# A change to a kernel

A Trainium2 kernel in Tile. Each change is traced through the code before it is run; then its result is given, and at the end why.

## The inputs

From the reference program:

~~~python
D_MODEL = 1024
BATCH = 1
SEQ = 1024
DEPTH = 1
N_MEM = 256
D_MIX = D_MODEL
RET_WIDTH = D_MIX // 2
RET_HEADS = 4
RET_HEAD_DIM = RET_WIDTH // RET_HEADS
POOL_WIDTH = D_MIX - RET_WIDTH
POOL_WINDOWS = (2, 4, 8, 16)
POOL_GROUP = POOL_WIDTH // len(POOL_WINDOWS)
IN_COLS = 4 * RET_WIDTH + POOL_WIDTH
CHUNK = 128
ROPE_BASE = 10000.0
XA_HEADS = 4
XA_HEAD_DIM = D_MODEL // XA_HEADS
D_FF = ((8 * D_MODEL // 3 + 255) // 256) * 256
CONV_WIDTH = 3
EPS = 1e-6
DEPTH_2 = 2
N_A_LAYERS = DEPTH_2 // 2
N_B_LAYERS = DEPTH_2 - N_A_LAYERS
HEAD_DIM = 128
GDN_HEADS = D_MODEL // HEAD_DIM
GDN_DK = HEAD_DIM
GDN_DV = HEAD_DIM
GDN_WIDTH = GDN_HEADS * HEAD_DIM
CONV_K = 4
CHUNK_2 = 64
FOX_HEADS = D_MODEL // HEAD_DIM
FOX_WIDTH = FOX_HEADS * HEAD_DIM
Q_BLOCK = 128
_drawn_inputs = setup_inputs
def setup_inputs(seed=0):
    out = dict(first_inputs(seed))
    for name, value in second_inputs(seed + 1).items():
        if name != "x":
            out[name + "_2"] = value
    return out
def setup_inputs(seed=0):
    import zlib
    import numpy as np
    out = dict(_drawn_inputs(seed))
    spreads = {}
    factors = {'ret_gn_g': 5.262,
     'xa_norm_g': 8.0,
     'mem_norm_g': 8.0,
     'ffn_norm_g': 3.037,
     'ffn_conv_b': 6.038,
     'kv_k_norm_2': 3.038,
     'fox_q_norm_2': 4.098}
    for name, (base, spread) in spreads.items():
        noise = np.random.default_rng([zlib.crc32(name.encode()), seed]).standard_normal(out[name].shape)
        drawn = base * np.exp(spread * noise) if base else spread * noise
        out[name] = __import__('jax').numpy.asarray(drawn.astype(out[name].dtype))
    for name, factor in factors.items():
        out[name] = (out[name] * factor).astype(out[name].dtype)
    return out
~~~

## The kernel

This version passes the check below. Parts that the changes do not touch are left out, as marked.

~~~python
import heapq
from contextlib import ExitStack, nullcontext
import numpy as np
import concourse.bass as bass
import concourse.tile as tile
from concourse import mybir
from concourse._compat import with_exitstack
F32 = mybir.dt.float32
F32R = mybir.dt.float32r
I32 = mybir.dt.int32
AF = mybir.ActivationFunctionType
ALU = mybir.AluOpType
AX = mybir.AxisListType
PSUM = bass.MemoryType.PSUM
DRAM = bass.MemoryType.DRAM
EPS = 1e-6
S = 1024
D = 1024
NKT = 8
NTB = 8
D_FF = 2816
NFF = D_FF // 128
RET_GAMMA = [1.0 - 2.0 ** (-5.0 - h) for h in range(4)]
POOL_WINDOWS = (2, 4, 8, 16)
C_ID, C_STRICT, C_TRI, C_NEG, C_END = 0, 128, 256, 384, 512
# ... lines 26 to 47 left out
P1 = {}
_o = 0
for _n, _k in (("mix_norm_g", 8), ("ret_gn_g", 4), ("pool_scale", 4), ("xa_norm_g", 8), ("mem_norm_g", 8),
               ("ffn_norm_g", 8), ("final_norm_g", 8), ("gdn_pre_norm_2", 8), ("gdn_o_norm_2", 1),
               ("gdn_post_norm_2", 8), ("kv_norm_2", 8), ("kv_k_norm_2", 1), ("fox_pre_norm_2", 8),
               ("fox_q_norm_2", 1), ("ffn_conv_b", 44)):
    P1[_n] = (_o, _k)
    _o += _k
P1_COLS = _o
POOL_ORDER = (3, 2, 1, 0)
VZ = [("v", 0), ("z", 0), ("v", 1), ("v", 2), ("v", 3), ("z", 1), ("z", 2), ("z", 3)]
# ... lines 59 to 64 stand in the diff
        b.append((name, 0, 8, c0, 128, gain))
    for ft in range(8):
        full("xa_wkv", ft * 128)
    for cg in range(4):
        for half in range(2):
            b.append(("xa_wkv", half * 512, 4, 1024 + cg * 256, 256, None))
    for h in range(4):
        for part in (2, 3, 0, 1):
            full("w_in", part * 512 + h * 128)
    for g in POOL_ORDER:
        full("w_in", 2048 + g * 128)
# ... lines 76 to 81 stand in the diff
    for i, n in DOWN:
        for ft in range(8):
            b.append(("ffn_w_down", i * 128, n, ft * 128, 128, None))
    for h in range(8):
        for part in (1, 0):
            full("gdn_w_in_2", part * 1024 + h * 128)
    for part, h in VZ + [("v", h) for h in range(4, 8)] + [("z", h) for h in range(4, 8)]:
        full("gdn_w_in_2", (2048 if part == "v" else 3072) + h * 128)
    for r0 in (0, 512):
        for cb in range(4):
            b.append(("gdn_w_out_2", r0, 4, cb * 256, 256, None))
    for ft in range(8):
        full("gdn_w_out_2", ft * 128)
    fox = {"k": ("kv_w_2", 0, "kv_norm_2"), "v": ("kv_w_2", 1024, "kv_norm_2"),
           "q": ("fox_w_in_2", 0, "fox_pre_norm_2"), "z": ("fox_w_in_2", 1024, "fox_pre_norm_2")}
    heads = [(kind, h) for h in range(8) for kind, h in [(k, h) for k in "kvq"] + [("z", z) for z in Z_IN.get(h, ())]]
    for kind, h in heads + [("z", z) for z in Z_END]:
        name, c0, gain = fox[kind]
        full(name, c0 + h * 128, gain)
# ... lines 101 to 104 left out
def _layout(given):
# ... lines 106 to 114 left out
    out["w_blocks"] = np.stack([padded(block(*x[:5])) for x in _blocks()])
# ... lines 116 to 118 left out
    for name, (o, k) in P1.items():
# ... lines 120 to 129 left out
T = dict(xw=6, nr0=2, nrm=2, gq0=10, gat0=1, gat1=3, gk1=1, gk2=7, gq=6, gq2=1, gk0=1, b0s=12, b1s=13, b0=12, b1=10,
# ... lines 131 to 135 left out
def tile_block(ctx, tc, t, out, dbg=None, stop=99):
    nc = tc.nc
    dbg = dbg or {}
    def dump(name, src, sub=None):
        if name in dbg:
            dst = dbg[name] if sub is None else sub(dbg[name])
            nc.sync.dma_start(out=dst, in_=src)
    mm = nc.tensor.matmul
    const = ctx.enter_context(tc.tile_pool(name="const", bufs=1))
    wp = ctx.enter_context(tc.tile_pool(name="wp", bufs=1))
    ab = ctx.enter_context(tc.tile_pool(name="ab", bufs=1))
    tiny = ctx.enter_context(tc.tile_pool(name="tiny", bufs=1))
    dram = ctx.enter_context(tc.tile_pool(name="dram", bufs=1, space=DRAM))
# ... lines 149 to 151 left out
    def pg(shape=(128, 512)):
        return psg.tile(list(shape), F32, tag="g", name="g")
    def pm(shape=(128, 512), dt=F32):
        return psm.tile(list(shape), dt, tag="m", name="m")
    cst = const.tile([128, C_END], F32, name="cst")
    ident = cst[:, C_ID:C_STRICT]
# ... lines 158 to 164 left out
    def prm(name, k=0, n=1):
        o = P1[name][0] + k
        return par[:, 0, o:o + n]
# ... lines 168 to 175 left out
    wnext = [0, 0]
# ... lines 177 to 179 left out
    def wload(i):
        _, _, nk, _, ncols, gain = wq[i]
        pool, bufs = (p0, 4) if i < 16 else (wp, 2)
        raw = pool.tile([128, nk, ncols], F32, tag="wraw", name="wraw", bufs=bufs)
        with tc.issue_after(wdma[i - 1].ins) if 0 < i < 20 else nullcontext():
            wdma[i] = nc.sync.dma_start(out=raw, in_=t["w_blocks"][i][:, :nk * ncols].rearrange("p (k c) -> p k c", k=nk))
        hi, lo = [wp.tile([128, nk, ncols], F32R, tag=nm, name=nm, bufs=3) for nm in ("whi", "wlo")]
# ... lines 187 to 193 left out
    def few_load(name, n, gain=None):
        raw = wp.tile([128, 8, n], F32, tag="wraw", name="fraw", bufs=2)
        nc.sync.dma_start(out=raw, in_=t[name].rearrange("p (k c) -> p k c", k=8))
        pair = wp.tile([128, 8, 2, n], F32R, tag="wpair", name="wpair")
        wsplit(pair[:, :, 0], pair[:, :, 1], raw, 8, gain)
        return pair
    def wtake(held=0):
        i = wnext[0]
        wnext[0] += 1
        wahead(i + LOOK + 1 - held)
        return wready.pop(i)
    def wahead(n):
        while wnext[1] < min(n, len(wq)) and wq[wnext[1]][0] not in held_back:
            wload(wnext[1])
            wnext[1] += 1
    def gemm_ft(consume, nk=NKT, act=None, order=None):
        whi, wlo = wtake()
        hi, lo = act or (ahi, alo)
        ps = [pg(), pg()]
        order = order or range(nk)
        for kt in order:
            for hf in range(2):
                c = slice(hf * 512, (hf + 1) * 512)
                mm(ps[hf], whi[:, kt, :], hi[kt][:, c], start=(kt == order[0]), stop=False)
                mm(ps[hf], whi[:, kt, :], lo[kt][:, c], start=False, stop=False)
            for hf in range(2):
                c = slice(hf * 512, (hf + 1) * 512)
                mm(ps[hf], wlo[:, kt, :], hi[kt][:, c], start=False, stop=(kt == order[-1]))
        for hf in range(2):
            consume(hf, ps[hf])
    def half_ft(w, hf, consume):
        whi, wlo = w
        c = slice(hf * 512, (hf + 1) * 512)
        ps = pg()
        for kt in range(8):
            mm(ps, whi[:, kt], ahi[kt][:, c], start=(kt == 0), stop=False)
            mm(ps, whi[:, kt], alo[kt][:, c], start=False, stop=False)
            mm(ps, wlo[:, kt], ahi[kt][:, c], start=False, stop=(kt == 7))
        consume(hf, ps)
    def split(hi, lo, src, scale=None):
        if scale is None:
            a = nc.scalar.copy(hi, src)
            return a, nc.vector.tensor_sub(lo, src, hi.bitcast(F32))
        a = nc.scalar.activation(out=hi, in_=src, func=AF.Copy, scale=scale)
        return a, nc.vector.scalar_tensor_tensor(out=lo, in0=src, scalar=scale, in1=hi.bitcast(F32),
                                                 op0=ALU.mult, op1=ALU.subtract)
    def rsqrt(y, ss, scale, eps):
        p, n = y.shape
        x = tiny.tile([p, n], F32, tag="rs_x", name="rs_x", bufs=4)
        a = tiny.tile([p, n], F32, tag="rs_a", name="rs_a", bufs=4)
        v = nc.vector
        v.tensor_scalar(x, ss, scale, eps, op0=ALU.mult, op1=ALU.add)
        v.tensor_scalar(y.bitcast(I32), x.bitcast(I32), -0.5, float(0x5F3759DF), op0=ALU.mult, op1=ALU.add)
        for _ in range(3):
            v.tensor_tensor(a, y, y, op=ALU.mult)
            v.scalar_tensor_tensor(out=a, in0=a, scalar=-0.5, in1=x, op0=ALU.mult, op1=ALU.mult)
            v.scalar_tensor_tensor(out=y, in0=a, scalar=1.5, in1=y, op0=ALU.add, op1=ALU.mult)
    kt_d = dram.tile([128, 8, 256], F32, name="kt_d")
    v_d = dram.tile([128, 2, 1024], F32, name="v_d")
# ... lines 253 to 258 stand in the diff
    at_d = dram.tile([8, 128, 8, 128], F32, name="at_d")
    gv_d = dram.tile([8, 128, 8, 128], F32, name="gv_d")
    gz_d = dram.tile([8, 128, S], F32, name="gz_d")
    dg_d = dram.tile([8, 8, 4, 32, 32], F32, name="dg_d")
    fk_d = dram.tile([8, S], F32, name="fk_d")
    x5_d = dram.tile([8, 128, D], F32, name="x5_d")
    c_d = dram.tile([8, S], F32, name="c_d")
    fo_d = dram.tile([8, 128, S], F32, name="fo_d")
    xs_d = dram.tile([8, 8, 4, 32, 32], F32, name="xs_d")
    xt_d = dram.tile([8, 8, 4, 32, 32], F32, name="xt_d")
    def to_rows(col, dst, pool):
        n = col.shape[-1]
        ps = pm((n, 128))
        nc.tensor.transpose(ps, col, ident)
# ... lines 273 to 275 left out
    def token_sums(acc, n=8):
        ss = tiny.tile([128, 8], F32, tag="tsum", name="tsum", bufs=3)
        for a in range(0, n, 4):
            w = min(4, n - a)
            ps = pm((128, w, 128))
            for j in range(w):
                nc.tensor.transpose(ps[:, j], acc[:, (a + j) * 128:(a + j + 1) * 128], ident)
            nc.vector.tensor_reduce(out=ss[:, a:a + w], in_=ps, axis=AX.X, op=ALU.add)
        return ss[:, :n]
    def rope_tables(pool):
        nc.sync.dma_start(out=alog, in_=t["gdn_a_log_2"].to_broadcast([128, 8]))
        nc.sync.dma_start(out=dtb, in_=t["gdn_dt_bias_2"].to_broadcast([128, 8]))
        nc.sync.dma_start(out=fb, in_=t["kv_forget_bias_2"].unsqueeze(0).to_broadcast([128, 8]))
        posi = pool.tile([128, S], I32, tag="q", name="posi", bufs=2)
        nc.sync.dma_start(out=posi, in_=t["positions"].to_broadcast([128, S]))
# ... lines 291 to 309 left out
        nc.scalar.activation(out=sinx, in_=ang, func=AF.Sin, scale=rc[:, R_SIGN:R_SIGN + 1])
        nc.scalar.activation(out=cos, in_=red, func=AF.Sin, scale=-1.0, bias=halfpi)
    rtc = ctx.enter_context(ExitStack())
    rtp = rtc.enter_context(tc.tile_pool(name="rtp", bufs=1, side="right", reuse_waits="tile"))
# ... lines 314 to 318 left out
    with tc.tile_pool(name="p0", bufs=1, reuse_waits="tile") as p0:
# ... lines 320 to 326 left out
        def squares(acc, src, first, n):
# ... lines 328 to 330 left out
            sq = p0.tile([128, n], F32, tag=f"sq{n}", name="sq", bufs=2)
            nc.scalar.activation(out=sq, in_=src, func=AF.Square)
            nc.gpsimd.tensor_tensor(acc, acc, sq, op=ALU.add)
        def load_mem(k):
            nc.sync.dma_start(out=memt[:, k:k + 2], in_=t["mem_t"][k * 128:(k + 2) * 128].rearrange("(k p) m -> p k m", p=128))
            for kt in (k, k + 1):
                last = split(mhi[:, kt], mlo[:, kt], memt[:, kt], scale=prm("mem_norm_g", kt))
# ... lines 338 to 349 left out
        def wk_ft(ft):
            whi, wlo = wtake()
# ... lines 352 to 357 left out
        def wv_cg(cg):
            ps = [pg((128, 256)), pg((128, 256))]
            for half in range(2):
                whi, wlo = wtake()
# ... lines 362 to 370 left out
        for k in range(0, 8, 2):
            last = load_mem(k)
            if k == 0:
                wahead(1)
        for ft in range(8):
# ... lines 376 to 383 left out
        nc.vector.tensor_tensor(kst, kst, rmb.unsqueeze(1).to_broadcast([128, 8, 256]), op=ALU.mult)
# ... lines 385 to 395 left out
    with tc.tile_pool(name="p1", bufs=1, reuse_waits="tile") as p1:
# ... lines 397 to 430 left out
        def retention(h, tiles):
# ... lines 432 to 450 left out
            st = p1.tile([128, 8, 128], F32, tag="vT", name="st")
# ... lines 452 to 471 left out
            ss = tiny.tile([128, 8], F32, tag="rss", name="rss", bufs=2)
            for a in range(2):
# ... lines 474 to 481 left out
                sq = p1.tile([128, 512], F32, tag="m1", name="sq", bufs=2)
# ... lines 483 to 487 left out
            for a in range(2):
# ... lines 489 to 494 left out
                v.scalar_tensor_tensor(out=yraw[h][:, c], in0=ps.rearrange("p a b -> p (a b)"),
                                       scalar=prm("ret_gn_g", h), in1=gs[:, c], op0=ALU.mult, op1=ALU.mult)
        def pool_gemm(g):
# ... lines 498 to 510 left out
            v.scalar_tensor_tensor(out=pl[:, 16:], in0=cur[:, PAD + 16:], scalar=1.0 / w, in1=u[:, PAD + 16:],
                                   op0=ALU.mult, op1=ALU.subtract)
            v.tensor_tensor(pl[:, :16], cur[:, PAD:PAD + 16], cnt, op=ALU.mult)
            v.tensor_tensor(pl[:, :16], pl[:, :16], u[:, PAD:PAD + 16], op=ALU.subtract)
            split(plhi, pllo, pl)
            return plhi, pllo
        def pool_out(g, pl):
            for hf in range(2):
# ... lines 519 to 523 left out
                nc.scalar.activation(out=yraw[4 + g][:, c], in_=ps, func=AF.Copy, scale=prm("pool_scale", g))
# ... lines 525 to 528 left out
        raw = p1.tile([128, 4, 128], F32, tag="m1", name="pwraw", bufs=2)
        nc.sync.dma_start(out=raw, in_=t["pool_w"][0].rearrange("g c d -> c g d"))
        split(pwhi, pwlo, raw)
        for g in POOL_ORDER:
            pool_out(g, pool_gemm(g))
        for kt in (0, 1, 2, 3, 7, 6, 5, 4):
            for hf in range(2):
                c = slice(hf * 512, (hf + 1) * 512)
                split(ahi[kt][:, c], alo[kt][:, c], yraw[kt][:, c])
            dump("ycat", yraw[kt], lambda d: d[kt])
    rtc.close()
    res_ctx = ctx.enter_context(ExitStack())
    res = res_ctx.enter_context(tc.tile_pool(name="res", bufs=1, reuse_waits="tile"))
    def new_acc(tag="acc", pool=None):
        return (pool or res).tile([128, S], F32, tag=tag, name=tag)
    def add_square(acc, first, src, c, sq=None):
        if sq is None:
            sq = acc[:, c] if first else res.tile([128, 512], F32, tag="sq", name="sq", bufs=2)
        nc.scalar.activation(out=sq, in_=src, func=AF.Square)
        if not first:
            nc.gpsimd.tensor_tensor(acc[:, c], acc[:, c], sq, op=ALU.add)
    def row_bcast(dst, col):
        for a in range(2):
            ps = pm((128, 4, 128))
            for j in range(4):
# ... lines 554 to 559 stand in the diff
        if acc is not None:
            add_square(acc, ft == 0, xT[ft][:, c], c, sq)
    def split_x(gain):
        for kt in range(8):
            for hf in range(2):
                c = slice(hf * 512, (hf + 1) * 512)
                last = split(ahi[kt][:, c], alo[kt][:, c], xT[kt][:, c], scale=gain[:, kt:kt + 1])
        return last
    acc = new_acc()
    xT = [res.tile([128, S], F32, tag=f"xT{i}", name=f"xT{i}") for i in range(8)]
    for ft in range(8):
        nc.sync.dma_start(out=xT[ft], in_=t["x_t"][ft * 128:(ft + 1) * 128])
        gemm_ft(lambda hf, ps: residual_add(ft, hf, ps, acc), order=(0, 1, 2, 3, 7, 6, 5, 4))
        dump("x1", xT[ft], lambda d: d[ft])
    if stop <= 1:
        return
    with tc.tile_pool(name="p3", bufs=1, reuse_waits="tile") as p3:
        for ft in range(4):
            nc.sync.dma_start(out=x1_d[ft], in_=xT[ft])
        split_x(prm("xa_norm_g", 0, 8))
        ss = token_sums(acc)
        r16 = tiny.tile([128, 8], F32, name="r16")
        rsqrt(r16, ss, 1.0 / D, EPS)
        nc.vector.tensor_scalar(r16, r16, 1.0 / 16.0, None, op0=ALU.mult)
        q, kv = {}, {}
        def xa_query(ft):
            q[ft] = [p3.tile([128, S], F32R, tag=nm, name=nm, bufs=3) for nm in ("qhi", "qlo")]
            def consume(hf, ps):
                c = slice(hf * 512, (hf + 1) * 512)
                split(q[ft][0][:, c], q[ft][1][:, c], ps)
            gemm_ft(consume)
        def xa_load(h):
            kv[h] = []
            raw = p3.tile([128, 2, 2, 256], F32, tag="phi", name="kvraw", bufs=2)
            for i, (nm, src) in enumerate((("k", kt_d[:, 2 * h:2 * h + 2]), ("v", v_d[:, :, h * 256:(h + 1) * 256]))):
                hi, lo = [p3.tile([128, 2, 256], F32R, tag=nm + o, name=nm + o, bufs=2) for o in ("hi", "lo")]
                nc.sync.dma_start(out=raw[:, i], in_=src)
                split(hi, lo, raw[:, i])
                kv[h] += [hi, lo]
        def xa_scores(h, hf):
            p = p3.tile([128, 4, 256], F32, tag="p", name="p", bufs=2)
            mx = tiny.tile([128, 4], F32, tag="mx", name="mx", bufs=2)
            sm = tiny.tile([128, 4], F32, tag="sm", name="sm", bufs=2)
            n0 = hf * 4
            khi, klo = kv[h][:2]
            for a in range(2):
# ... lines 606 to 615 left out
                nc.vector.tensor_reduce(out=mx[:, c2], in_=ps, axis=AX.X, op=ALU.max)
                nc.vector.scalar_tensor_tensor(out=mx[:, c2], in0=mx[:, c2], scalar=-1.0,
                                               in1=r16[:, n0 + a * 2:n0 + a * 2 + 2], op0=ALU.mult, op1=ALU.mult)
                for j in range(2):
                    i = a * 2 + j
                    nc.scalar.activation(out=p[:, i], in_=ps[:, j], func=AF.Exp, scale=r16[:, n0 + i:n0 + i + 1],
# ... lines 622 to 626 left out
        def xa_values(h, hf, p):
            phi, plo = [p3.tile([128, 2, 512], F32R, tag=nm, name=nm, bufs=2) for nm in ("phi", "plo")]
            for mb in range(2):
                ps = pm((128, 4, 128))
                for i in range(4):
                    nc.tensor.transpose(ps[:, i], p[:, i, mb * 128:(mb + 1) * 128], ident)
                split(phi[:, mb], plo[:, mb], ps.rearrange("p a b -> p (a b)"))
            c = slice(hf * 512, (hf + 1) * 512)
            vhi, vlo = kv[h][2:]
            for fb in range(2):
                kt = 2 * h + fb
                ps = pg()
# ... lines 639 to 643 left out
                if kt < 4:
                    nc.scalar.copy(xT[kt][:, c], ps)
                else:
                    split(ahi[kt][:, c], alo[kt][:, c], ps)
# ... lines 648 to 650 left out
        ps = {}
        for h in range(4):
# ... lines 653 to 661 left out
            elif h == 2:
# ... lines 663 to 666 left out
                for kt in range(4):
                    for hf in range(2):
                        c = slice(hf * 512, (hf + 1) * 512)
                        split(ahi[kt][:, c], alo[kt][:, c], xT[kt][:, c])
                    nc.sync.dma_start(out=xT[kt], in_=x1_d[kt])
                xa_values(2, 1, ps[2, 1])
                ps[3, 1] = xa_scores(3, 1)
                xa_values(3, 0, ps[3, 0])
                xa_values(3, 1, ps[3, 1])
        acc = new_acc()
        def xo_put(ft, hf, ps):
# ... lines 678 to 689 stand in the diff
        return
    gfp = const.tile([128, 8], F32, name="gfp")
    gf2 = const.tile([128, 8], F32, name="gf2")
    nc.vector.tensor_tensor(gf2, prm("final_norm_g", 0, 8), prm("final_norm_g", 0, 8), op=ALU.mult)
    nc.vector.tensor_tensor(gfp, prm("final_norm_g", 0, 8), prm("gdn_pre_norm_2", 0, 8), op=ALU.mult)
    v = nc.vector
    stc = ExitStack()
    stp = stc.enter_context(tc.tile_pool(name="stp", bufs=1, side="right", reuse_waits="tile"))
    op = {}
    for nm in ("B11", "B21", "T2"):
# ... lines 700 to 735 stand in the diff
                split(hi[:, 0], lo[:, 0], rv[:, 0])
            else:
                split(hi[:, 0], lo[:, 0], rg[:, 0])
                split(hi[:, 1], lo[:, 1], rv[:, 1])
# ... lines 740 to 746 stand in the diff
        nm, u, half = PROD[n]
        hi, lo = op[nm]
        whi, wlo = [x[:, half] for x in units[u, j]]
        more = {} if start else {"skip_group_check": True}
        for k in range(4):
# ... lines 752 to 796 stand in the diff
        v.scalar_tensor_tensor(out=c, in0=a[:, 1:1 + S], scalar=par[:, 1, 44 + j:45 + j], in1=c, op0=ALU.mult, op1=ALU.add)
# ... lines 798 to 861 stand in the diff
    acc, acc2 = new_acc(), new_acc("acc2", res2)
    xT = [res.tile([128, S], F32, tag=f"xT{i}", name=f"xT{i}") for i in range(8)]
    hpc = ExitStack()
    hp = hpc.enter_context(tc.tile_pool(name="hp", bufs=1, side="right", reuse_waits="tile"))
    def hidden(i, hi, lo):
        raw = hp.tile([128, S], F32, tag="hraw", name="hraw", bufs=3)
        nc.sync.dma_start(out=raw, in_=hid_d[i])
        split(hi, lo, raw)
    def down_last(ft, hf, ps):
        c = slice(hf * 512, (hf + 1) * 512)
        sq = None if ft == 0 else res.tile([128, 512], F32, tag="sq", name="sq", bufs=2)
        residual_add(ft, hf, ps, acc, sq)
        nc.sync.dma_start(out=x4_d[ft, :, c], in_=xT[ft][:, c])
        if ft == 0:
            nc.scalar.activation(out=acc2[:, c], in_=xT[0][:, c], func=AF.Square, scale=prm("final_norm_g"))
        else:
            v.scalar_tensor_tensor(out=acc2[:, c], in0=sq, scalar=gf2[:, ft:ft + 1], in1=acc2[:, c], op0=ALU.mult, op1=ALU.add)
    def six(first):
        tiles = [[hp.tile([128, S], F32R, tag=f"h{x}{k}", name=f"h{x}") for x in "hl"] for k in range(6)]
        for k, (hi, lo) in enumerate(tiles):
# ... lines 882 to 888 stand in the diff
        hidden(6 + ft, ahi[ft], alo[ft])
    g3 = six(14)
    for ft in range(8):
        gemm_ft(lambda hf, ps: residual_add(ft, hf, ps, None))
    for k in (6, 7):
        hidden(14 + k, ahi[k], alo[k])
    g3 = g3[0] + ahi[6:], g3[1] + alo[6:]
    for ft in range(8):
        gemm_ft(lambda hf, ps: down_last(ft, hf, ps), act=g3, order=(6, 7, 0, 1, 2, 3, 4, 5))
    split_x(gfp)
    hpc.close()
    for ft in range(8):
        dump("x3", xT[ft], lambda d: d[ft])
# ... lines 902 to 904 left out
    psx = ctx.enter_context(ExitStack())
    psm = psx.enter_context(tc.tile_pool(name="psm2", bufs=6, space=PSUM, reuse_waits="tile"))
    psg = psx.enter_context(tc.tile_pool(name="psg2", bufs=2, space=PSUM, reuse_waits="tile"))
# ... lines 908 to 912 left out
    def tick(limit=None):
        while side and side[0][0] <= clock[0]:
            _, k, gen = heapq.heappop(side)
            d = next(gen, None)
            if d is not None:
# ... lines 918 to 927 left out
    def gemm_half(w, hf, consume, kts, cols=None, bank=pg, po=None, part=(0, 8)):
        whi, wlo = w
        c = slice(hf * 512, (hf + 1) * 512)
        cs = cols or slice(0, 128)
        po = po or bank()
        for i, kt in list(enumerate(kts))[slice(*part)]:
            mm(po, whi[:, i, cs], ahi[kt][:, c], start=(i == 0), stop=False)
            mm(po, whi[:, i, cs], alo[kt][:, c], start=False, stop=False)
            mm(po, wlo[:, i, cs], ahi[kt][:, c], start=False, stop=(i == len(kts) - 1))
            if i % 2 == 1 and i < len(kts) - 1:
                step()
        if consume is None:
            return po
# ... lines 941 to 948 stand in the diff
            gemm_half(w, hf, put, K8, bank=bank)
    def gemm_few(w, hf, n, bank=pg):
        c = slice(hf * 512, (hf + 1) * 512)
        ps = bank()
        for kt in range(8):
            both = w[:, kt].rearrange("p a b -> p (a b)")
            if kt % 2 == 0:
                mm(ps[:2 * n], both, ahi[kt][:, c], start=(kt == 0), stop=False)
                mm(ps[:n], w[:, kt, 0], alo[kt][:, c], start=False, stop=False)
            else:
                mm(ps[:n], w[:, kt, 0], alo[kt][:, c], start=False, stop=False)
                mm(ps[:2 * n], both, ahi[kt][:, c], start=False, stop=(kt == 7))
# ... lines 961 to 963 left out
    def few_cols(dst, parts, n):
        ps = pm((128, 4, 2, n))
        for j in range(4):
            nc.tensor.transpose(ps[:, j].rearrange("p a b -> p (a b)"), parts[:, j * 128:(j + 1) * 128], ident[:2 * n, :2 * n])
# ... lines 968 to 971 left out
    p6c, r0c, atc, prep = [ctx.enter_context(ExitStack()) for _ in range(4)]
    r0 = r0c.enter_context(tc.tile_pool(name="r0", bufs=1, side="right", reuse_waits="tile"))
    p5c = ExitStack()
    p5 = p5c.enter_context(tc.tile_pool(name="p5", bufs=1, side="right", reuse_waits="tile"))
# ... lines 976 to 978 left out
    rft = tiny.tile([128, 16], F32, name="rft")
    rf, rt = rft[:, :8], rft[:, 8:]
    abT = {}
    def ab_half(hf):
        ps = gemm_few(wab, hf, 16, pm)
        abT[hf] = p5.tile([32, 512], F32, tag="abT", name="abT", bufs=2)
        nc.scalar.copy(abT[hf], ps)
        step()
    psk = [[None] * 2 for _ in range(2)]
    w = wtake()
    for hf in range(2):
        ab_half(hf)
        psk[0][hf] = gemm_half(w, hf, None, K8)
    st = p5.tile([128, 16], F32, name="st")
    abc = r0.tile([128, 8, 16], F32, name="abc")
    def norms():
        nonlocal normed
        v.tensor_scalar(st[:, :8], token_sums(acc), 1.0 / D, EPS, op0=ALU.mult, op1=ALU.add)
        s2 = token_sums(acc2)
        v.tensor_scalar(s2, s2, 1.0 / D, None, op0=ALU.mult)
        v.scalar_tensor_tensor(out=st[:, 8:], in0=st[:, :8], scalar=EPS, in1=s2, op0=ALU.mult, op1=ALU.add)
        rsqrt(rft, st, 1.0, 0.0)
        yield T["nrm"]
        few_cols(abc[:, :4], abT[0], 16)
        few_cols(abc[:, 4:], abT[1], 16)
        to_rows(rft, fk_d[0:2], p5)
        nc.sync.dma_start(out=rtb, in_=fk_d[1:2].to_broadcast([128, S]))
# ... lines 1006 to 1009 left out
    for hf in range(2):
# ... lines 1011 to 1017 left out
    pat = atc.enter_context(tc.tile_pool(name="pat", bufs=1, side="right", reuse_waits="tile"))
    p7 = prep.enter_context(tc.tile_pool(name="p7", bufs=1, side="right", reuse_waits="tile"))
# ... lines 1020 to 1025 left out
    p7.tile([128, 2, 4, 128], F32R, tag="rg", name="rg", bufs=2)
    for nm in ("e", "at"):
        p7.tile([128, 8, 128], F32, tag=nm, name=nm)
    p7.tile([128, 2, S], F32, tag="kq", name="kq", bufs=2)
    p6 = p6c.enter_context(tc.tile_pool(name="p6", bufs=1, reuse_waits="tile"))
# ... lines 1031 to 1046 left out
    def gates():
        v.tensor_tensor(abc, abc, rt.unsqueeze(2).to_broadcast([128, 8, 16]), op=ALU.mult)
        abh = abc.rearrange("p n j -> p j n")
        v.tensor_tensor(xa, abh[:, 0:8], dtb.unsqueeze(2).to_broadcast([128, 8, 8]), op=ALU.add)
        nc.scalar.activation(out=alog, in_=alog, func=AF.Exp)
        bt = gcol["beta"]
        nc.scalar.activation(out=bt, in_=abh[:, 8:16], func=AF.Exp, scale=-1.0)
        softplus(xa, xa, sp)
        v.tensor_tensor(xa, xa, alog.unsqueeze(2).to_broadcast([128, 8, 8]), op=ALU.mult)
        v.tensor_scalar(gcol["g"], xa, -1.0, None, op0=ALU.mult)
        split(ghi, glo, gcol["g"])
        v.tensor_scalar(bt, bt, 1.0, None, op0=ALU.add)
        v.reciprocal(out=bt, in_=bt)
        yield T["gat1"]
        g2 = gcol["g"].rearrange("p h n -> p (h n)")
        ps = pm((128, 2, 64))
        mm(ps[:, 0], tri, g2, start=True, stop=True)
        mm(ps[:, 1], ones, g2, start=True, stop=True)
        nc.scalar.activation(out=gcol["eg"].rearrange("p h n -> p (h n)"), in_=ps[:, 0], func=AF.Exp)
        nc.scalar.activation(out=gcol["egl"].rearrange("p h n -> p (h n)"), in_=ps[:, 1], func=AF.Exp)
        v.tensor_scalar(gcol["neg"], gcol["eg"], -1.0, None, op0=ALU.mult)
# ... lines 1068 to 1071 left out
    def conv_in(pool, bufs=2):
# ... lines 1073 to 1079 left out
    def row_sums(ss, src, dst=None):
        for a in range(2):
# ... lines 1082 to 1089 left out
            for j in range(4):
                sq = p7.tile([128, 128], F32, tag="sq", name="sq", bufs=1)
                nc.scalar.activation(out=sq, in_=ps[:, j], func=AF.Square, accum_out=ss[:, a * 4 + j:a * 4 + j + 1])
    kqs, es = {}, {}
    def gdn_k(h, a):
# ... lines 1095 to 1098 left out
        for x in range(2):
            s4 = slice(x * 4, x * 4 + 4)
            rg = p7.tile([128, 2, 4, 128], F32R, tag="rg", name="rg", bufs=2)
# ... lines 1102 to 1110 left out
        nc.gpsimd.tensor_tensor(e, e, tri.unsqueeze(1).to_broadcast([128, 8, 128]), op=ALU.mult)
# ... lines 1112 to 1131 left out
        at = p7.tile([128, 8, 128], F32, tag="at", name="at")
# ... lines 1133 to 1146 left out
    def solve_base(g4):
        A, X, T = [p7.tile([128, 32, 32], F32, tag=nm, name=nm) for nm in ("A", "X", "T")]
# ... lines 1149 to 1160 left out
    def solve_rest(h):
# ... lines 1162 to 1170 left out
        ps = pm((128, 8, 32))
# ... lines 1172 to 1177 left out
        ps = pm((128, 8, 32))
# ... lines 1179 to 1185 left out
        lo, hi = slice(0, 64), slice(64, 128)
        yield T["sr3"]
        ps = pm((128, 8, 64))
# ... lines 1189 to 1192 left out
        ps = pm((128, 8, 64))
# ... lines 1194 to 1254 left out
    def gdn_loop(g):
# ... lines 1256 to 1260 left out
            at = lp.tile([128, 4, 128], F32, tag="at", name="at", bufs=2)
# ... lines 1262 to 1273 left out
        def gates(n, o):
            zn = lp.tile([128, 4, 128], F32, tag="zn", name="zn", bufs=2)
            nc.sync.dma_start(out=zn, in_=gz_d[s4, :, n * 128:(n + 1) * 128].rearrange("h p c -> p h c"))
            return n, o, zn
# ... lines 1278 to 1292 left out
        for n in range(8):
# ... lines 1294 to 1296 left out
            W = lp.tile([128, 4, 128], F32, tag="W", name="W")
# ... lines 1298 to 1337 left out
            ss = lp.tile([128, 4], F32, tag="sso", name="sso", bufs=2)
            sq = lp.tile([128, 128], F32, tag="sq", name="sq")
# ... lines 1340 to 1355 left out
        for hf in range(2):
# ... lines 1357 to 1366 left out
    def both():
# ... lines 1368 to 1382 left out
    lp = lpc.enter_context(tc.tile_pool(name="lp", bufs=1, reuse_waits="tile"))
    pv = pvc.enter_context(tc.tile_pool(name="pv", bufs=1, side="right", reuse_waits="tile"))
# ... lines 1385 to 1395 left out
    for hf in range(2):
# ... lines 1397 to 1402 left out
    py = pyc.enter_context(tc.tile_pool(name="py", bufs=1, side="right", reuse_waits="tile"))
    yT = [py.tile([128, S], F32, tag=f"y{i}", name=f"y{i}") for i in range(8)]
    acys = [py.tile([128, 512], F32, name=f"acy{hf}") for hf in range(2)]
    def out_put(ft, add):
        def consume(hf, ps):
# ... lines 1408 to 1412 left out
            acc = acys[hf]
# ... lines 1414 to 1416 left out
            sq = py.tile([128, 512], F32, tag="sq", name="sq")
# ... lines 1418 to 1435 left out
    for ft in range(8):
# ... lines 1437 to 1443 left out
    p9 = p9c.enter_context(tc.tile_pool(name="p9", bufs=1, side="right", reuse_waits="tile"))
    def col_sums(dst, acc):
        ps = pm((128, 4, 128))
# ... lines 1447 to 1450 left out
    def post(hf, acy):
        c = slice(hf * 512, (hf + 1) * 512)
        s4 = slice(hf * 4, hf * 4 + 4)
        ss = tiny.tile([128, 4], F32, tag="ssy", name="ssy", bufs=2)
# ... lines 1455 to 1459 left out
        for ft in range(6):
# ... lines 1461 to 1464 left out
        rb = p9.tile([128, 512], F32, tag="rb", name="rb", bufs=2)
        ps = pm((128, 4, 128))
# ... lines 1467 to 1480 left out
        for ft in range(8):
# ... lines 1482 to 1498 left out
    for ft in range(8):
# ... lines 1500 to 1509 left out
    pe = pac.enter_context(tc.tile_pool(name="pe", bufs=1, reuse_waits="tile"))
# ... lines 1511 to 1514 left out
        return pool.tile(list(shape), dt, tag=tag or name, name=name or tag, **({"bufs": bufs} if bufs else {}))
# ... lines 1516 to 1522 left out
    def fox_kq(kind, h):
        raw = ft_([128, S], F32, tag="raw", name="raw", bufs=2)
        ss = ft_([128, 8], F32, tag="fss", name="fss", bufs=2)
        def stat(hf, sq):
# ... lines 1527 to 1542 left out
            hi, lo = hilo(kind, h)
# ... lines 1544 to 1550 left out
        def consume(hf, ps):
            sq = ft_([128, 512], F32, tag="sq", name="sq", bufs=3)
# ... lines 1553 to 1556 left out
    def fox_v(h):
        hi, lo = hilo("v", h)
# ... lines 1559 to 1567 left out
        def consume(hf, ps):
            raw = ft_([128, 512], F32, tag="sq", name="vraw", bufs=3)
# ... lines 1570 to 1594 left out
    def attention(h):
# ... lines 1596 to 1599 left out
        def scores(u, r):
# ... lines 1601 to 1614 left out
            for x in range(nbk):
# ... lines 1616 to 1620 left out
                full = w if x < nbk - 1 else w - 128
# ... lines 1622 to 1650 left out
        def values(u, jp):
            if jp == 0:
                po[u] = pm((128, 256))
            o = po[u]
            th, tl = pt.pop((u, jp))
            for x in range(2):
                jb = 2 * jp + x
                i0 = 128 if jb == 2 * u + 1 else 0
                bc = slice(jb * 128, (jb + 1) * 128)
                mm(o[:, i0:], vh[:, bc], th[:, x, i0:], start=(jb == 0), stop=False)
                mm(o[:, i0:], vl[:, bc], th[:, x, i0:], start=False, stop=False)
                mm(o[:, i0:], vh[:, bc], tl[:, x, i0:], start=False, stop=(jb == 2 * u + 1))
            if jp < u:
                return
            c = slice(u * 256, (u + 1) * 256)
            if h == 7:
                v.tensor_tensor(og[7][:, c], o, og[7][:, c], op=ALU.mult)
            else:
                ost = ft_([128, 256], F32, tag="ost", name="ost", bufs=2)
                v.tensor_copy(ost, o)
                nc.sync.dma_start(out=fo_d[h, :, c], in_=ost)
# ... lines 1672 to 1690 left out
        v.tensor_tensor(fc, fcol, r5.unsqueeze(2).to_broadcast([128, 8, 8]), op=ALU.mult)
        v.tensor_tensor(fc, fc, fb.unsqueeze(1).to_broadcast([128, 8, 8]), op=ALU.add)
# ... lines 1693 to 1697 left out
        ps = pm((128, 2, 64))
# ... lines 1699 to 1716 left out
        ps = gemm_few(wf, hf, 8)
# ... lines 1718 to 1723 left out
    for w, put in first:
# ... lines 1725 to 1730 left out
    pools["pa"] = pac.enter_context(tc.tile_pool(name="pa", bufs=1, reuse_waits="tile"))
    f_half(1)
    for w, put in first:
# ... lines 1734 to 1740 left out
    def fox_head(h, kinds):
        for kind in kinds:
            put = fox_v(h) if kind == "v" else fox_kq(kind, h)
# ... lines 1744 to 1746 left out
    def fox_gate(h):
        put = fox_z(h)
        w = wtake()
        for hf in range(2):
# ... lines 1751 to 1765 left out
        for hf in range(2):
# ... lines 1767 to 1770 left out
    pz = ctx.enter_context(tc.tile_pool(name="pz", bufs=1, reuse_waits="tile"))
# ... lines 1772 to 1797 left out
        (whi, wlo), k = w[kt // 4], kt % 4
# ... lines 1799 to 1838 left out
~~~

## The check

Each version is built for the chip and then run in the instruction-level simulator with its race detector on. The run must end, and the outputs must be finite and agree with the reference within bounds. A version can fail by a data race, a semaphore race, a deadlock, NaN or inf, wrong values, a read of memory that it has not written, or a refusal by the build. The simulator fills memory that was never written with NaN and refuses most reads of bytes that still belong to an earlier tile. Tile gives a tile its slot at its first write; tiles of one tag take their slots in the order in which the code first writes them, while other ready work may be reordered; a deadlock over slots is found when the kernel is built. The race detector takes semaphore waits and drains, with what follows from them, as order. Queue order serves between TensorE's matmuls and transposes, except in the row-tile case below; on another engine it does not order a compute instruction's write after an earlier compute instruction's read, whatever the distance. It also counts as data races, when nothing orders them, two engines on one PSUM bank and 32-partition quadrant, reads included; two matmuls from different row tiles of one tiling mode into one bank and quadrant; and two Pool instructions in which different Q7 cores both read or both write the same 16 partitions, the cores being counted from each operand's start partition. A wait on an engine's compute instruction covers its earlier compute instructions. Most reads of SBUF or PSUM bytes last written under another tensor's name are refused, padding included.

## Change 1, to the kernel above

~~~diff
--- before.py
+++ after.py
@@ -59,6 +59,7 @@
 Z_IN = {2: (0,), 3: (1,), 4: (2,), 5: (3,)}
 Z_END = (4, 7, 5, 6)
 DOWN = ((0, 6), (6, 8), (14, 8))
+AHEAD = 4
 def _blocks():
     b = []
     def full(name, c0, gain=None):
@@ -76,6 +77,8 @@
     for name in ("w_out", "xa_wq", "xa_wo"):
         for ft in range(8):
             full(name, ft * 128)
+    for ft in range(4, 8):
+        full("xa_wo", ft * 128)
     for i in range(NFF):
         full("ffn_w_up", i * 128)
         full("ffn_w_up", D_FF + i * 128)
@@ -253,6 +256,7 @@
     x1_d = dram.tile([4, 128, S], F32, name="x1_d")
     x2_d = dram.tile([8, 128, S], F32, name="x2_d")
     hid_d = dram.tile([NFF, 128, S], F32, name="hid_d")
+    up_d = dram.tile([AHEAD, 128, 2, 512], F32, name="up_d")
     x4_d = dram.tile([8, 128, S], F32, name="x4_d")
     kq_d = dram.tile([8, 128, 8, 2, 128], F32, name="kq_d")
     kn_d = dram.tile([8, 128, 8, 128], F32, name="kn_d")
@@ -554,6 +558,19 @@
                 n = a * 4 + j
                 mm(ps[:, j], col[:, n:n + 1].to_broadcast([128, 128]), ident, start=True, stop=True)
             nc.scalar.copy(dst[:, a * 512:(a + 1) * 512], ps.rearrange("p a b -> p (a b)"))
+    def norm_stat(acc, hf):
+        ss = tiny.tile([128, 4], F32, tag="hss", name="hss", bufs=2)
+        r = tiny.tile([128, 4], F32, tag="hr", name="hr", bufs=2)
+        ps = pm((128, 4, 128))
+        for j in range(4):
+            nc.tensor.transpose(ps[:, j], acc[:, hf * 512 + j * 128:hf * 512 + (j + 1) * 128], ident)
+        nc.vector.tensor_reduce(out=ss, in_=ps, axis=AX.X, op=ALU.add)
+        rsqrt(r, ss, 1.0 / D, EPS)
+        yield
+        ps = pm((128, 4, 128))
+        for j in range(4):
+            mm(ps[:, j], r[:, j:j + 1].to_broadcast([128, 128]), ident, start=True, stop=True)
+        yield ps.rearrange("p a b -> p (a b)")
     def residual_add(ft, hf, ps, acc, sq=None):
         c = slice(hf * 512, (hf + 1) * 512)
         nc.vector.tensor_tensor(xT[ft][:, c], ps, xT[ft][:, c], op=ALU.add)
@@ -678,12 +695,17 @@
             residual_add(ft, hf, ps, acc)
             c = slice(hf * 512, (hf + 1) * 512)
             nc.sync.dma_start(out=x2_d[ft, :, c], in_=xT[ft][:, c])
-        for ft in range(6):
+        mano = ctx.enter_context(ExitStack())
+        mano.enter_context(tc.manual_schedule(engines={mybir.EngineType.PE}))
+        for ft in range(4):
             gemm_ft(lambda hf, ps: xo_put(ft, hf, ps))
-        w67 = [wtake(), wtake(1)]
-        for hf in range(2):
-            for ft in (6, 7):
-                half_ft(w67[ft - 6], hf, lambda hf, ps: xo_put(ft, hf, ps))
+        for ft in range(4, 8):
+            half_ft(wtake(), 0, lambda hf, ps: xo_put(ft, hf, ps))
+        stat = norm_stat(acc, 0)
+        for ft in range(4, 8):
+            half_ft(wtake(), 1, lambda hf, ps: xo_put(ft, hf, ps))
+            if ft < 6:
+                rps = next(stat)
         for ft in range(8):
             dump("x2", xT[ft], lambda d: d[ft])
     if stop <= 2:
@@ -700,36 +722,41 @@
         op[nm] = [stp.tile([128, 4, 512], F32R, name=nm + x) for x in "hl"]
     for i, nm in enumerate(("T1", "T3", "B22", "T4")):
         op[nm] = [x[:, 2 * i:2 * i + 2].rearrange("p a (b c) -> p (a b) c", b=2) for x in (ahi_t, alo_t)]
-    rb = stp.tile([128, S], F32, name="rb")
-    raws, units = {}, {}
+    raws, units, ups = {}, {}, {}
     first_up = next(i for i, x in enumerate(wq) if x[0] == "ffn_w_up")
     assert wnext == [first_up, first_up]
+    h0, h1 = slice(0, 512), slice(512, 1024)
+    def two():
+        return stp.tile([128, 2, 512], F32, tag="two", name="two")
+    def up_raw(n, pool, tag):
+        raw = pool.tile([128, 2, 4, 128], F32, tag=tag, name="r" + tag, bufs=2)
+        nc.sync.dma_start(out=raw, in_=t["w_blocks"][n].rearrange("p (h k c) -> p h k c", h=2, k=4))
+        return raw
     def up_load(j):
-        if j >= NFF:
-            return
-        i = first_up + 2 * j
-        rg = wp.tile([128, 2, 4, 128], F32, tag="wraw", name="rg", bufs=2)
-        rv = stp.tile([128, 2, 4, 128], F32, tag="rv", name="rv", bufs=2)
-        for raw, n in ((rg, i), (rv, i + 1)):
-            nc.sync.dma_start(out=raw, in_=t["w_blocks"][n].rearrange("p (h k c) -> p h k c", h=2, k=4))
+        rg, rv = up_raw(first_up + 2 * j, wp, "wraw"), up_raw(first_up + 2 * j + 1, stp, "rv")
         sm = stp.tile([128, 2, 4, 128], F32, tag="sm", name="sm")
         g = nc.gpsimd
         g.tensor_tensor(sm[:, 1], rv[:, 0], rv[:, 1], op=ALU.add)
         g.tensor_tensor(rv[:, 0], rg[:, 0], rv[:, 0], op=ALU.subtract)
         g.tensor_tensor(sm[:, 0], rv[:, 1], rv[:, 0], op=ALU.subtract)
         raws[j] = rg, rv, sm
-    UNITS = []
-    for j in range(NFF):
-        UNITS += [(0, j), (1, j)] + ([(3, j - 1)] if j else []) + [(2, j)]
+    UNITS = [(0, j) for j in range(AHEAD)] + [(u, j) for u in (1, 2, 3) for j in (0, 1)]
+    for j in range(2, AHEAD):
+        UNITS += [(1, j)] + ([(3, j - 1)] if j > 2 else []) + [(2, j)]
+    for j in range(AHEAD, NFF):
+        UNITS += [(0, j), (1, j), (3, j - 1), (2, j)]
     UNITS.append((3, NFF - 1))
     made = [0]
-    def up_make(n):
+    def up_make(n=1):
         for u, j in UNITS[made[0]:made[0] + n]:
             made[0] += 1
-            if u == 0:
+            hi, lo = units[u, j] = [wp.tile([128, 2, 4, 128], F32R, tag=nm, name=nm, bufs=3) for nm in ("whi", "wlo")]
+            if u == 0 and j < AHEAD:
+                split(hi, lo, up_raw(first_up + 2 * j, wp, "wraw"))
+                continue
+            if j not in raws:
                 up_load(j)
             rg, rv, sm = raws[j]
-            hi, lo = [wp.tile([128, 2, 4, 128], F32R, tag=nm, name=nm, bufs=3) for nm in ("whi", "wlo")]
             if u < 2:
                 split(hi, lo, (rg, sm)[u])
             elif u == 2:
@@ -740,7 +767,6 @@
                 del raws[j]
             if u == 1:
                 nc.gpsimd.tensor_tensor(rg[:, 0], rg[:, 1], sm[:, 0], op=ALU.subtract)
-            units[u, j] = hi, lo
     PROD = {1: ("B11", 0, 0), 2: ("B21", 0, 1), 3: ("B22", 3, 0), 4: ("T4", 3, 1), 5: ("T1", 1, 1), 6: ("T2", 1, 0),
             7: ("T3", 2, 0)}
     def product(ps, n, j, start):
@@ -752,45 +778,51 @@
             mm(ps, whi[:, k], hi[:, k], start=(start and k == 0), stop=False, **more)
             mm(ps, whi[:, k], lo[:, k], start=False, stop=False, **more)
             mm(ps, wlo[:, k], hi[:, k], start=False, stop=(k == 3), **more)
-    def norm_half(hf):
-        c = slice(hf * 512, (hf + 1) * 512)
-        ss = tiny.tile([128, 4], F32, tag="hss", name="hss", bufs=2)
-        r = tiny.tile([128, 4], F32, tag="hr", name="hr", bufs=2)
-        ps = pm((128, 4, 128))
-        for j in range(4):
-            nc.tensor.transpose(ps[:, j], acc[:, hf * 512 + j * 128:hf * 512 + (j + 1) * 128], ident)
-        v.tensor_reduce(out=ss, in_=ps, axis=AX.X, op=ALU.add)
-        rsqrt(r, ss, 1.0 / D, EPS)
-        ps = pm((128, 4, 128))
-        for j in range(4):
-            mm(ps[:, j], r[:, j:j + 1].to_broadcast([128, 128]), ident, start=True, stop=True)
-        nc.scalar.copy(rb[:, c], ps.rearrange("p a b -> p (a b)"))
-        for k in range(8):
-            v.scalar_tensor_tensor(out=xT[k][:, c], in0=xT[k][:, c], scalar=prm("ffn_norm_g", k), in1=rb[:, c],
-                                   op0=ALU.mult, op1=ALU.mult)
-            if hf == 0:
-                hi, lo = op["B11" if k < 4 else "B21"]
-                split(hi[:, k % 4], lo[:, k % 4], xT[k][:, c])
-    def token_blocks():
-        h0, h1 = slice(0, 512), slice(512, 1024)
-        for k in range(4):
-            b11, b12, b21, b22 = xT[k][:, h0], xT[k][:, h1], xT[k + 4][:, h0], xT[k + 4][:, h1]
-            t3 = res.tile([128, 512], F32, tag="sq", name="t3", bufs=2)
-            v.tensor_tensor(t3, b22, b12, op=ALU.subtract)
-            v.tensor_tensor(b12, b12, b11, op=ALU.subtract)
-            v.tensor_tensor(b11, b11, t3, op=ALU.add)
-            nc.gpsimd.tensor_tensor(b21, b21, b11, op=ALU.subtract)
-            for nm, x in (("T2", b11), ("T1", b12), ("T3", t3), ("B22", b22), ("T4", b21)):
-                hi, lo = op[nm]
-                split(hi[:, k], lo[:, k], x)
-    norm_half(0)
+    def put(nm, k, x):
+        split(op[nm][0][:, k], op[nm][1][:, k], x)
+    rb = two()[:, 0]
+    nc.scalar.copy(rb, rps)
+    for k in range(8):
+        v.scalar_tensor_tensor(out=xT[k][:, h0], in0=xT[k][:, h0], scalar=prm("ffn_norm_g", k), in1=rb, op0=ALU.mult, op1=ALU.mult)
+        put("B11" if k < 4 else "B21", k % 4, xT[k][:, h0])
+    for k in range(4):
+        nc.scalar.activation(out=xT[k][:, h1], in_=xT[k][:, h1], func=AF.Copy, scale=prm("ffn_norm_g", k))
+        v.scalar_tensor_tensor(out=xT[k][:, h1], in0=xT[k + 4][:, h1], scalar=prm("ffn_norm_g", k + 4), in1=xT[k][:, h1],
+                               op0=ALU.mult, op1=ALU.subtract)
     up_make(3)
-    norm_half(1)
-    token_blocks()
+    stat = norm_stat(acc, 1)
+    for j in range(AHEAD):
+        X, y, st = pg(), pg(), two()
+        product(X, 1, j, True)
+        nc.scalar.copy(st[:, 0], X)
+        product(y, 2, j, True)
+        v.tensor_tensor(st[:, 1], y, st[:, 0], op=ALU.add)
+        nc.sync.dma_start(out=up_d[j], in_=st)
+        up_make()
+        if j < 2:
+            rps = next(stat)
+    rb = acc[:, h0]
+    nc.scalar.copy(rb, rps)
+    for k in range(4):
+        v.tensor_tensor(xT[k][:, h1], xT[k][:, h1], rb, op=ALU.mult)
+        v.tensor_tensor(xT[k][:, h0], xT[k][:, h1], xT[k][:, h0], op=ALU.add)
+        put("T2", k, xT[k][:, h0])
+    for k in range(4):
+        put("T3", k, xT[k][:, h1])
+    for k in range(4):
+        b22 = xT[k + 4][:, h1]
+        v.scalar_tensor_tensor(out=b22, in0=b22, scalar=prm("ffn_norm_g", k + 4), in1=rb, op0=ALU.mult, op1=ALU.mult)
+        t1 = res.tile([128, 512], F32, tag="sq", name="t1", bufs=2)
+        v.tensor_tensor(t1, b22, xT[k][:, h0], op=ALU.subtract)
+        put("T1", k, t1)
+    for k in range(4):
+        put("B22", k, xT[k + 4][:, h1])
+        nc.gpsimd.tensor_tensor(xT[k + 4][:, h0], xT[k + 4][:, h0], xT[k][:, h0], op=ALU.subtract)
+    for k in range(4):
+        put("T4", k, xT[k + 4][:, h0])
     res_ctx.close()
     p4c = ExitStack()
     p4 = p4c.enter_context(tc.tile_pool(name="p4", bufs=1, reuse_waits="tile"))
-    ups = {}
     def conv(j, a):
         c = p4.tile([128, S], F32, tag="c", name="c", bufs=3)
         nc.scalar.activation(out=c, in_=a[:, 2:], func=AF.Identity, scale=par[:, 2, j:j + 1], bias=prm("ffn_conv_b", j))
@@ -798,64 +830,117 @@
         v.scalar_tensor_tensor(out=c, in0=a[:, 0:S], scalar=par[:, 1, j:j + 1], in1=c, op0=ALU.mult, op1=ALU.add)
         return c
     def new_a():
-        a = p4.tile([128, 2 + S], F32, tag="a", name="a", bufs=3)
+        a = p4.tile([128, 2 + S], F32, tag="a", name="a", bufs=4)
         nc.gpsimd.memset(a[:, :2], 0.0)
         return a
-    def keep(ps, nm, bufs):
+    def keep(nm, bufs, ps, more=None):
         x = p4.tile([128, 512], F32, tag=nm, name=nm, bufs=bufs)
-        nc.scalar.copy(x, ps)
+        if more is None:
+            nc.scalar.copy(x, ps)
+        else:
+            v.tensor_tensor(x, ps, more, op=ALU.add)
         return x
-    def up_first(j):
-        X = pg()
-        product(X, 1, j, True)
-        P1 = keep(X, "P1", 1)
+    def gates(j):
+        u = ups[j]
+        u["g"] = g = conv(j, u["ag"])
+        nc.scalar.activation(out=g, in_=g, func=AF.Silu)
+    def values(j):
+        u = ups.pop(j)
+        c = conv(NFF + j, u["av"])
+        v.tensor_tensor(u["g"], u["g"], c, op=ALU.mult)
+        nc.sync.dma_start(out=hid_d[j], in_=u["g"])
+    def p12(j):
+        u = ups[j] = {"X": pg(), "ag": new_a()}
+        product(u["X"], 1, j, True)
+        P1 = keep("P1", 1, u["X"])
         y = pg()
         product(y, 2, j, True)
-        ag = new_a()
-        v.tensor_tensor(ag[:, 2:514], y, P1, op=ALU.add)
-        ups[j] = [X, ag]
-    def up_pair(j):
-        last = ups.get(j - 1)
+        v.tensor_tensor(u["ag"][:, 2:514], y, P1, op=ALU.add)
+    def p6(j, U2=None):
+        if j >= AHEAD:
+            u = ups[j]
+            product(u["X"], 6, j, False)
+            u["U2"] = keep("U2", 2, u["X"])
+            return
+        u = ups[j] = {}
+        if U2 is None:
+            U2 = p4.tile([128, 512], F32, tag="U2", name="U2", bufs=2)
+            nc.sync.dma_start(out=U2, in_=up_d[j, :, 0])
+        ps = pg()
+        product(ps, 6, j, True)
+        u["U2"] = U2
+        v.tensor_tensor(U2, ps, U2, op=ALU.add)
+    def p5(j):
+        u = ups[j]
+        if j < AHEAD:
+            u["X"] = pg()
+        product(u["X"], 5, j, j < AHEAD)
+        u["W"] = keep("W", 2, u["X"], u["U2"] if j < AHEAD else None)
+    def p7(j):
+        u = ups[j]
+        u["Y"] = pm()
+        product(u["Y"], 7, j, True)
+    def c22(j):
+        u = ups[j]
+        u["av"] = new_a()
+        v.tensor_tensor(u["av"][:, 514:], u["Y"], u["W"], op=ALU.add)
+    def p3(j):
+        u = ups[j]
+        product(u["X"], 3, j, False)
+        if j < AHEAD:
+            u["ag"] = new_a()
+            nc.sync.dma_start(out=u["ag"][:, 2:514], in_=up_d[j, :, 1])
+            v.tensor_tensor(u["ag"][:, 514:], u["X"], u["U2"], op=ALU.add)
+        else:
+            nc.scalar.copy(u["ag"][:, 514:], u["X"])
+        gates(j)
+    def p4_(j):
+        u = ups[j]
+        product(u["Y"], 4, j, False)
+        v.tensor_tensor(u["av"][:, 2:514], u["Y"], u["U2"], op=ALU.add)
+        values(j)
+    both = two()
+    for j in range(2):
+        nc.sync.dma_start(out=both[:, j], in_=up_d[j, :, 0])
+    for j in range(2):
+        p6(j, both[:, j])
+    for j in range(2):
+        p7(j)
+        up_make()
+    for j in range(2):
+        p5(j)
+        c22(j)
+        up_make()
+    for j in range(2):
+        p3(j)
+    for j in range(2):
+        p4_(j)
+        up_make()
+    for j in range(2, NFF + 1):
+        if AHEAD <= j < NFF:
+            p12(j)
+            up_make()
         if j < NFF:
-            X, ag = ups[j]
-            product(X, 6, j, False)
-            U2 = keep(X, "U2", 2)
-        up_make(1)
-        if last:
-            product(last[0], 3, j - 1, False)
-            nc.scalar.copy(last[1][:, 514:], last[0])
-            last[1] = g = conv(j - 1, last[1])
-            nc.scalar.activation(out=g, in_=g, func=AF.Silu)
+            p6(j)
+            up_make()
+        if j > 2:
+            p3(j - 1)
         if j < NFF:
-            product(X, 5, j, False)
-            W = keep(X, "W", 2)
-        if last:
-            up_make(1)
-            X1, g, Y, U1, av = last
-            product(Y, 4, j - 1, False)
-            v.tensor_tensor(av[:, 2:514], Y, U1, op=ALU.add)
-            u = conv(NFF + j - 1, av)
-            v.tensor_tensor(g, g, u, op=ALU.mult)
-            nc.sync.dma_start(out=hid_d[j - 1], in_=g)
-            del ups[j - 1]
+            p5(j)
+        if j > 2:
+            p4_(j - 1)
+            up_make()
         if j < NFF:
-            Y = pm()
-            product(Y, 7, j, True)
-            av = new_a()
-            v.tensor_tensor(av[:, 514:], Y, W, op=ALU.add)
-            ups[j] = [X, ag, Y, U2, av]
-            up_make(1)
-    for j in range(NFF + 1):
-        if j < NFF:
-            up_first(j)
-            up_make(1)
-        up_pair(j)
+            p7(j)
+            c22(j)
+            up_make()
     assert made[0] == len(UNITS)
     p4c.close()
     stc.close()
     for i in range(first_up, first_up + 2 * NFF):
         wdma[i] = wdma[first_up - 1]
     wnext[:] = [first_up + 2 * NFF] * 2
+    wahead(wnext[0] + 3)
     res_ctx = ctx.enter_context(ExitStack())
     res = res_ctx.enter_context(tc.tile_pool(name="res", bufs=1, reuse_waits="tile"))
     res2 = res_ctx.enter_context(tc.tile_pool(name="res2", bufs=1, reuse_waits="tile"))
@@ -882,7 +967,6 @@
             hidden(first + k, hi, lo)
         return [x[0] for x in tiles], [x[1] for x in tiles]
     g1 = six(0)
-    wahead(wnext[0] + 2)
     for ft in range(8):
         nc.sync.dma_start(out=xT[ft], in_=x2_d[ft])
         gemm_ft(lambda hf, ps: residual_add(ft, hf, ps, None), nk=6, act=g1)
@@ -941,8 +1025,6 @@
         consume(hf, po)
         step()
     K8 = list(range(8))
-    mano = ctx.enter_context(ExitStack())
-    mano.enter_context(tc.manual_schedule(engines={mybir.EngineType.PE}))
     def gemm_full(put, bank=pg):
         w = wtake()
         for hf in range(2):
~~~

### Trace

**Step 1. Hunks.**
- `AHEAD = 4`. `_blocks` gains four extra `xa_wo` blocks (ft 4..7).
- New DRAM tile `up_d` [4,128,2,512].
- `norm_stat` is a generator: one `pm` tile, tiny tags `hss`/`hr`, then a second `pm` tile.
- Output projection: manual PE order now begins here. ft 0..3 run whole; ft 4..7 run by halves, with the statistic of half 0 in between.
- `rb` becomes tag `two` (stp, one slot). `up_make` and `UNITS` are reordered.
- Operand formation is rewritten. Products 1 and 2 of j 0..3 run early and go to `up_d`.
- The product loop is rewritten. `a` has 4 slots.
- `wahead` of 3 moves before `res`. The old `mano` lines go.

**Step 2. Weight blocks.** Takes: 4 in `gemm_ft`, 4 for half 0, 4 for half 1, so 12. Blocks: 8 plus 4, so 12, in the order 0..7, 4..7. This meets `assert wnext == [first_up, first_up]`, provided `ffn_w_up` is held back (that line is left out; the assert already needed it). One pair is held at a time.

**Step 3. Half-0 statistic.** Is `acc[:, 0:512]` complete when transposed? `residual_add` for half 0 of ft 4..7 is written before `next(stat)`, and Tile tracks RAW on `acc`. At ft=4 come transposes, reduce and rsqrt; at ft=5 come the broadcast matmuls. `rps` is PSUM, so closing `p3` does not touch it; its reader is `nc.scalar.copy(rb, rps)`. Later half-1 squares write columns 512..1023 only.

**Step 4. Operand algebra.** With g the gain and r the row scale: `xT[k][:, h1]` becomes g·x12, then g·x22 − g·x12, and after `rb` it is B22−B12 = T3. `xT[k][:, h0]` becomes T3+B11 = T2. `t1` = B22−T2 = B12−B11 = T1. B22 is normalised in place before `t1`. `xT[k+4][:, h0]` becomes B21−T2 = T4. All five match the removed `token_blocks`. B11 and B21 are split before their sources are overwritten, and the raw x22 is read by the first subtraction before it is scaled.

**Step 5. Second `rb`.** `rb = acc[:, h0]` overwrites half 0 of `acc`. Its last readers are the half-0 transposes; the half-1 statistic reads h1. The write is under the same tensor, and Tile orders WAR.

**Step 6. Is `two` with one slot a cycle?** First `rb`: its readers are the eight multiplies, written before the first `st`. Each `st` ends at its store to `up_d[j]`. `both` is taken after st(3), and no `two()` follows. Closed.

**Step 7. Weight slots (3) under fixed PE order.** `up_make(3)` gives (0,0),(0,1),(0,2). The early loop adds (0,3),(1,0),(1,1),(2,0), each behind the finished unit 0 of j=0..3. Live after it: (1,0),(1,1),(2,0).
- p7(0) frees (2,0), so (2,1) is made; p7(1) frees that, so (3,0); p5(0) frees (1,0), so (3,1); p5(1) frees (1,1), so (1,2); p4_(0) frees (3,0), so (2,2); p4_(1) frees (3,1), so (1,3).
- Could (2,1) be tied to (1,0)'s slot, which p5(0) frees only after p7(1)? That would be a cycle under strict rotation. A slot is given from the free pool at first write, and at that point (2,0)'s slot is the free one.

**Step 8. Loop j=2 onward.**
- j=2: (3,2) waits for p5(2); (2,3) follows p7(2).
- j=3: (0,4) waits for p5(3); p4_(2) frees (3,2) for (1,4); (3,3) follows p7(3).
- j=4: p12 frees (0,4) for (2,4); p5 gives (0,5); p4_(3) gives (1,5); p7 gives (3,4). This is the steady state.
- j=21: makes (2,21), then (3,21) after p5. j=22: p3(21) and p4_(21). The `made` assert holds.

Every unit is made before its product in program order.

**Step 9. Raw weights.** `wraw` and `rv` have two slots, `sm` one. rg0 and rg1 live until (3,0) and (3,1), both listed before (1,2). rg3 loads at (1,3), rg4 at (0,4) after (3,2). `sm` ends within unit 1 (split, then the Pool subtract), so sm(1) can follow sm(0). For j<4 unit 0 uses its own raw tile, and `up_load` reloads rg, so the Pool overwrite of `rg[:, 0]` harms nothing.

**Step 10. Product sums.** `up_d` holds P1 and P1+P2. U2 = P6+P1; X = P5 with W = X+U2; X+P3+U2 goes to `ag[514:]`; Y = P7, c22 = Y+W; Y+P4+U2 goes to `av[2:514]`. The old path gives the same sums. P5 and P7 start with `start=True`, which the Trainium skill requires to reset the written bits of a bank; P3 and P4 accumulate in that bank after the read. Each vector add has one PSUM input.

**Step 11. Other slots.** `a`: av0, av1, ag0, ag1 are four live tiles for four slots; conv frees them. Later at most av(j−1), ag(j), ag(j−1), av(j). `c`: g0, g1 and one conv make three. U2 and W hold two. `pg`: at most X(j−1), X(j), y, as before. `pm`: Y0 and Y1 together; the pool's count is left out, though the old loop also took the next Y near the last.
`ag` is wholly written: memset 0..1, DMA 2..513, add 514..1025.

**Step 12. Space.** Left region at the `p4` stage: c 12288, a 4·4104=16416 (about 16512 padded), P1 2048, U2 4096, W 4096: about 39040 bytes. `res` with the same `stp` on the right: acc 4096, xT 32768, sq 4096 = 40960, larger and already fitting; `two` replaces `rb` byte for byte.

**Step 13. Names.** Functions `p3`, `p5`, `p6`, `p7` shadow pools bound only earlier or later; `p4_` leaves pool `p4` intact. Local `P1` is inside `p12`, while `prm` reads the global. Later `gates`, `both`, `put` rebind after their last use here.

**Step 14. Early `wahead(+3)` and early `mano`.** Three down blocks wait for the last three units' slots, and those products need nothing from them. The down GEMMs take PSUM and operands in program order, so a fixed PE order fits them. No line closes `mano`; it is now entered earlier on the same stack.

**Step 15. Weighing.** No fault found in the printed lines. The riskiest new access is the write of unit (2,1) while (1,0) and (1,1) still wait for p5; the free slot left by p7(0) closes it. Hidden `pm` count and the wider manual order leave some doubt of a deadlock. The forecast is a pass.

Verdict before the run: it passes the check (chance of passing: 77 in 100).

### Result

The version passed the check. It also gave the right result on a Trainium2 chip.

## Why change 1 passed

A near version deadlocked:

~~~text
DeadlockException: Deadlock detected!
Tile P1_5739 (needed by I-5740, InstTensorCopy from kernel.py::839) is waiting for a slot of tag 'P1' (without tag= or offset=, a tile's tag is its name) of pool 'p4' (bufs=1); all of that tag's slots are held by P1_5614.
Tile a_5867 (needed by I-5868, InstMemset from kernel.py::834) is waiting for a slot of tag 'a' (without tag= or offset=, a tile's tag is its name) of pool 'p4' (bufs=4); all of that tag's slots are held by a_5715, a_5725, a_5797, a_5857.
Tile rwraw_5917 (needed by I-5918, InstDMACopy from kernel.py::733) is waiting for a slot of tag 'wraw' of pool 'wp' (bufs=2); all of that tag's slots are held by rwraw_5632, rwraw_5775.
[cut]
~~~

From that version to this one:

~~~diff
--- before.py
+++ after.py
@@ -865,5 +865,5 @@
         u = ups[j] = {}
         if U2 is None:
-            U2 = p4.tile([128, 512], F32, tag="P1", name="P1")
+            U2 = p4.tile([128, 512], F32, tag="U2", name="U2", bufs=2)
             nc.sync.dma_start(out=U2, in_=up_d[j, :, 0])
         ps = pg()
~~~

The riskiest place is the slot of `U2` where the `j < AHEAD` products hand over to the later ones. In `p6`, `U2` of j=2 and j=3 lives until `p4_` adds it, and `p4_(3)` is written in the j=4 trip, after `p12(4)` and `p6(4)`.

The near version put that tile in tag `P1`, which has one slot. `keep("P1", 1, u["X"])` in `p12(4)` then needs the slot of `U2` of j=3. That slot is freed only after product 4 of j=3. Under the manual PE order, product 4 of j=3 stands behind product 6 of j=4. Product 6 accumulates into the same `X` that the copy must read first, so the cycle closes.

The message fits. `P1_5739`, wanted by an InstTensorCopy, waits on `P1_5614`, which is likely j=3's `U2` under the name `P1`. The waits for `a` and `wraw` are likely consequences.

Here `tag="U2", name="U2", bufs=2` leaves `P1` to `p12` alone. `U2` of j=4 takes the slot of j=2, freed by `p4_(2)` in trip 3. `U2` of j=5 takes that of j=3, freed by `p4_(3)` in trip 4. The rule comes from the code's PE order and the build's message.

The trace in hindsight. The forecast was right. The recounts agree: 12 takes for 12 blocks, the unit order of steps 7 and 8, 39040 and 40960 bytes. Step 11 decides the case, but only by "U2 and W hold two"; it did not follow `U2` of j=3 past `p12(4)`, so the nearest cycle closed by a count and not by an order. Steps 2 and 11 leaned on left-out lines: `held_back`, and the `pg` and `pm` bank counts. The pass settles the doubts of step 15 about `pm` and the wider manual order for this build, and the right result on the chip agrees.

To carry over. When a tile borrows a one-slot tag under a fixed PE order, check whether its last reader follows a matmul that must wait for the tag's next tile to be written. Check this at the trip where one kind of iteration hands over to another.
